# A change to a kernel

A Trainium2 kernel in raw Bass. Each change is traced through the code before it is run; then its result is given, and at the end why.

## The inputs

From the reference program:

~~~python
D_MODEL = 1024
BATCH = 1
SEQ = 1024
DEPTH = 1
D_MIX = 1024
HEAD_DIM = 64
BLOCK = 128
A_HEADS = 8
A_KV_HEADS = 2
A_REP = A_HEADS // A_KV_HEADS
A_WIDTH = A_HEADS * HEAD_DIM
WINDOW = 128
B_HEADS = 8
B_NOPE = 64
B_ROPE = 32
B_V = 64
B_WIDTH = B_HEADS * B_V
Q_LORA = 384
KV_LORA = 256
ROPE_BASE = 10000.0
EPS = 1e-6
IN_SIZES = (
    A_WIDTH,
    A_KV_HEADS * HEAD_DIM,
    A_KV_HEADS * HEAD_DIM,
    A_WIDTH,
    Q_LORA,
    KV_LORA,
    B_ROPE,
    B_WIDTH,
)
IN_COLS = int(sum(IN_SIZES))
kernel_name = "hymba_swa_sink_alibi_mla_encoder"
_drawn_inputs = setup_inputs
def setup_inputs(seed: int = 0) -> dict:
    key = jax.random.key(seed)
    ks = jax.random.split(key, 12)
    f32 = jnp.float32
    x = jax.random.normal(ks[0], (BATCH, SEQ, D_MODEL), f32)
    norm_mix = 1.0 + 0.01 * jax.random.normal(ks[1], (DEPTH, D_MODEL), f32)
    w_in = jax.random.normal(ks[2], (DEPTH, D_MODEL, IN_COLS), f32) * D_MODEL ** -0.5
    attn_sink = 0.5 * jax.random.normal(ks[3], (DEPTH, A_HEADS), f32)
    q_a_norm = 1.0 + 0.01 * jax.random.normal(ks[4], (DEPTH, Q_LORA), f32)
    w_uq = jax.random.normal(ks[5], (DEPTH, Q_LORA, B_HEADS * (B_NOPE + B_ROPE)), f32) * Q_LORA ** -0.5
    kv_a_norm = 1.0 + 0.01 * jax.random.normal(ks[6], (DEPTH, KV_LORA), f32)
    w_ukv = jax.random.normal(ks[7], (DEPTH, KV_LORA, B_HEADS * (B_NOPE + B_V)), f32) * KV_LORA ** -0.5
    w_out = jax.random.normal(ks[8], (DEPTH, D_MIX, D_MODEL), f32) * D_MIX ** -0.5
    final_norm = 1.0 + 0.01 * jax.random.normal(ks[9], (D_MODEL,), f32)
    return {"x": x, "norm_mix": norm_mix, "w_in": w_in, "attn_sink": attn_sink,
            "q_a_norm": q_a_norm, "w_uq": w_uq, "kv_a_norm": kv_a_norm, "w_ukv": w_ukv,
            "w_out": w_out, "final_norm": final_norm}
def setup_inputs(seed=0):
    import zlib
    import numpy as np
    out = dict(_drawn_inputs(seed))
    spreads = {}
    factors = {'norm_mix': 8.0, 'attn_sink': 8.0, 'q_a_norm': 8.0, 'kv_a_norm': 8.0, 'final_norm': 5.694}
    for name, (base, spread) in spreads.items():
        noise = np.random.default_rng([zlib.crc32(name.encode()), seed]).standard_normal(out[name].shape)
        drawn = base * np.exp(spread * noise) if base else spread * noise
        out[name] = __import__('jax').numpy.asarray(drawn.astype(out[name].dtype))
    for name, factor in factors.items():
        out[name] = (out[name] * factor).astype(out[name].dtype)
    return out
~~~

## The kernel

This version passes the check below. Parts that the changes do not touch are left out, as marked.

~~~python
from contextlib import ExitStack
import numpy as np
import concourse.bass as bass
from concourse import mybir
F32 = mybir.dt.float32
F32R = mybir.dt.float32r
ALU = mybir.AluOpType
ACT = mybir.ActivationFunctionType
AX = mybir.AxisListType
P = 128
SEQ = 1024
D = 1024
NT = SEQ // P
KT = D // P
HALF = 512
HEADS = 8
HD = 64
GROUPS = 2
REP = HEADS // GROUPS
ROPE = 32
HR = ROPE // 2
QK = HD + ROPE
# ... lines 23 to 28 left out
B_SCALE = QK ** -0.5
# ... lines 30 to 34 left out
GB = KR + ROPE
NA = P + QL
NW = NA + KVL + ROPE
BASE = 16512
POOL_HEADS = (3, 2, 2) + (3,) * 13
SLOPE = [2.0 ** -(h + 1) for h in range(HEADS)]
def f(ap):
    return ap.bitcast(F32)
def encoder(nc, x, norm_mix, w_in, attn_sink, q_a_norm, w_uq, kv_a_norm, w_ukv, w_out, final_norm,
            rope_nat, rope_q, dist, out):
    q_scr = nc.dram_tensor("q_nope_scratch", [HEADS * HD, SEQ], F32, kind="Internal").ap()
    qr_scr = nc.dram_tensor("q_rope_scratch", [2, P, SEQ], F32, kind="Internal").ap()
    k_scr = nc.dram_tensor("k_nope_scratch", [HEADS * HD, SEQ], F32, kind="Internal").ap()
    kr_scr = nc.dram_tensor("k_rope_scratch", [ROPE, SEQ], F32, kind="Internal").ap()
    t_scr = nc.dram_tensor("t_scratch", [2, 4, HALF, HALF], F32, kind="Internal").ap()
    v_scr = nc.dram_tensor("v_scratch", [SEQ, HEADS * HD], F32, kind="Internal").ap()
    with ExitStack() as ctx:
        def sem(name):
            return ctx.enter_context(nc.semaphore(name))
        def at(name, kb, shape, dt=F32):
            return nc.alloc_sbuf_tensor_at(name, shape, dt, offset=BASE + int(kb * 1024))
        ident = at("ident", 0, [P, P])
        stat = at("stat", 0.5, [P, 96])
        sinkb = at("sinkb", 0.875, [P, HEADS])
        nsink = at("nsink", 0.90625, [P, HEADS])
        hT_hi = at("hT_hi", 1, [P, KT, SEQ], F32R)
        hT_lo = at("hT_lo", 33, [P, KT, SEQ], F32R)
# ... lines 62 to 71 left out
        kr_n = at("kr_n", 152, [P, NT, ROPE])
        kr_r = at("kr_r", 153, [P, NT, ROPE])
        kr_t = at("kr_t", 154, [P, 4, NT, HR])
        r_nat = at("r_nat", 156, [P, 2, NT, HR])
        vA = at("vA", 157, [P, NT, GROUPS, P], F32R)
        latT_hi = at("latT_hi", 165, [P, LT, SEQ], F32R)
        latT_lo = at("latT_lo", 185, [P, LT, SEQ], F32R)
        uq_raw = at("uq_raw", 115, [P, QLT, HEADS, QK])
        uq_hi = at("uq_hi", 124.5, [P, QLT, 6, P], F32R)
        uq_lo = at("uq_lo", 133.5, [P, QLT, 6, P], F32R)
        ukv_raw = at("ukv_raw", 65, [P, KVLT, HEADS, P])
        uk_hi = at("uk_hi", 73, [P, KVLT, HEADS, HD], F32R)
        uk_lo = at("uk_lo", 77, [P, KVLT, HEADS, HD], F32R)
        uv_hi = at("uv_hi", 81, [P, KVLT, HEADS, HD], F32R)
        uv_lo = at("uv_lo", 85, [P, KVLT, HEADS, HD], F32R)
        stage = at("stage", 89, [P, 4, HALF])
        r_tmp = at("r_tmp", 97, [P, 4, HALF])
        r_q = at("r_q", 105, [P, 2, SEQ])
        q_st = at("q_st", 65, [P, HEADS, SEQ], F32R)
        k_hi2 = at("k_hi2", 97, [P, GROUPS, SEQ], F32R)
        k_lo2 = at("k_lo2", 105, [P, GROUPS, SEQ], F32R)
# ... lines 93 to 97 left out
        p_w = at("p_w", 142, [P, 2, REP, 3 * P])
# ... lines 99 to 101 left out
        Y = at("Y", 165, [P, KT, SEQ])
# ... lines 103 to 108 left out
        q_1 = at("q_1", 65, [P, 2, SEQ], F32R)
        q_2 = at("q_2", 73, [P, 2, SEQ], F32R)
        k_1 = at("k_1", 81, [P, 2, SEQ], F32R)
        k_2 = at("k_2", 89, [P, 2, SEQ], F32R)
# ... lines 113 to 120 stand in the diff
        k_raw = at("k_raw", 119, [P, SEQ])
        vB = at("vB", 124.5, [P, 2, NT, P], F32R)
        p_b = at("p_b", 148.5, [P, 4, SEQ])
        wo_raw = at("wo_raw", 132.5, [P, 4, HALF])
# ... lines 125 to 172 left out
        s_wh, s_wr = sem("w_hi_ready"), sem("w_ready")
        s_gh, s_g, s_ga, s_ge = sem("last_gated_half"), sem("gated_done"), sem("gated_act"), sem("gated_evacuated")
        s_ws, s_wm, s_wnm, s_we, s_wrd, s_wp = (sem(n) for n in (
            "w_scores", "w_max", "w_negmax", "w_exp", "w_recip", "w_probs_pool"))
        s_wpd = sem("w_probs_dve")
        s_wT, s_wTh, s_wTl, s_wpv, s_wol, s_wo, s_wy = (sem(n) for n in (
# ... lines 179 to 185 stand in the diff
            "b_scores", "b_negmax", "b_exp", "b_recip", "b_probs"))
        s_bT, s_bTh, s_bTl, s_bpv, s_bol, s_bo, s_by = (sem(n) for n in (
            "b_transposed", "b_pT_hi", "b_pT_lo", "b_pv", "b_o_lo", "b_o", "b_y"))
        s_woi = [sem(f"wo_in{i}") for i in range(4)]
# ... lines 190 to 216 left out
        def wait_all_stored(eng):
            for i in range(4):
                eng.wait_ge(s_st[i], 16 * len(range(i, len(UP), 4)))
        M_COLS = [KA] + [QA + P * i for i in range(4)] + [GA + P * i for i in range(4)] \
            + [GB + P * i for i in range(4)]
        NM = len(M_COLS)
        N_WIN_JOB = 2 * (NM - 5)
# ... lines 224 to 232 left out
        W_UNITS = NT * GROUPS
        W_FIRST = [sum(len(w_keys(v)) for v in range(u)) for u in range(W_UNITS + 1)]
# ... lines 235 to 251 left out
        QUARTERS = (slice(0, HALF // 2), slice(HALF // 2, HALF))
        def first_half(t):
            return 0 if t >= 4 else 1
        B_UNITS = HEADS * NT
# ... lines 256 to 260 left out
        def _(sp):
# ... lines 262 to 292 left out
            sp.dma_start(uq_raw[:, :, :, :],
                         w_uq.rearrange("(k p) (h c) -> p k h c", p=P, c=QK)).then_inc(s_uqi, 16)
# ... lines 295 to 298 left out
            def load_w(m):
                if m >= 2:
                    sp.wait_ge(s_wr, m - 1)
# ... lines 302 to 308 left out
            for j, (kind, t, h) in enumerate(UP):
                wait_up_copied(sp, j)
                src, cols = stage[:, j % 4, :], slice(h * HALF, (h + 1) * HALF)
                if kind == "r":
                    dst = qr_scr[t, :, cols]
                elif kind == "q":
                    dst = q_scr[t * P:(t + 1) * P, cols]
                elif kind == "kr":
                    dst, src = kr_scr[:, cols], stage[0:ROPE, j % 4, :]
                elif kind == "k":
                    dst = k_scr[t * P:(t + 1) * P, cols]
                else:
                    dst = v_scr[t * P:(t + 1) * P, :]
# ... lines 322 to 347 left out
            store_wt(1)
            load_w(7)
            load_wt(3)
# ... lines 351 to 382 stand in the diff
                    sp.wait_ge(s_sp, 2 * (h - 1))
# ... lines 384 to 401 stand in the diff
            for k in range(4):
                sp.dma_start(wo_raw[:, k, :], w_out[k * P:(k + 1) * P, 0:HALF]).then_inc(s_woi[k], 16)
            sp.wait_ge(s_sp2, HEADS)
# ... lines 405 to 436 left out
            for i, t in enumerate(OUT_ORDER):
                for half, done in ((0, s_on0), (1, s_on1)):
# ... lines 439 to 441 left out
                    sp.wait_ge(done, i + 1)
# ... lines 443 to 446 left out
        def _(pool):
            def split(raw, hi, lo, done_hi, n_hi, done):
                nc.gpsimd.tensor_scalar(hi, raw, 1.0, 1.0, ALU.mult, ALU.mult).then_inc(done_hi, 1)
                pool.wait_ge(done_hi, n_hi)
                last = nc.gpsimd.tensor_tensor(lo, raw, f(hi), ALU.subtract)
                if done is not None:
                    last.then_inc(done, 1)
                return last
# ... lines 455 to 458 left out
            for k in range(KT):
                pool.wait_ge(s_wnh, k + 1)
                for w0, w1 in ((0, NA), (NA, NW)):
                    nc.gpsimd.tensor_tensor(wn_lo[:, k, w0:w1], wn_raw[:, k % 3, w0:w1], f(wn_hi[:, k, w0:w1]),
                                            ALU.subtract).then_inc(s_wnr, 1)
            pool.wait_ge(s_uqi, 16)
            pool.wait_ge(s_xT, 2 * NT)
            for part in range(2):
                for k in range(QLT):
                    for dst, c, w in ((slice(0, 4), 0, HD), (4, HD, HR), (5, HD + HR, HR)):
# ... lines 469 to 474 left out
                        if part == 0:
                            last = nc.gpsimd.tensor_scalar(hi, raw, 1.0, 1.0, ALU.mult, ALU.mult)
                        else:
                            last = nc.gpsimd.tensor_tensor(lo, raw, f(hi), ALU.subtract)
# ... lines 479 to 482 left out
            for part in range(2):
                for k in range(KVLT):
                    for hi, lo, c in ((uk_hi, uk_lo, 0), (uv_hi, uv_lo, HD)):
                        raw = ukv_raw[:, k, :, c:c + HD]
                        if part == 0:
                            last = nc.gpsimd.tensor_scalar(hi[:, k, :, :], raw, 1.0, 1.0, ALU.mult, ALU.mult)
                        else:
                            last = nc.gpsimd.tensor_tensor(lo[:, k, :, :], raw, f(hi[:, k, :, :]), ALU.subtract)
# ... lines 491 to 493 left out
            def split_w(m):
# ... lines 495 to 497 left out
                else:
                    pool.wait_ge(s_g, 2 * (m - 1))
                split(w_raw[:, m % 2, :, :], w_hi[:, m % 2, :, :], w_lo[:, m % 2, :, :], s_wh, m + 1, s_wr)
            def probs_w(u):
                pool.wait_ge(s_wrd, u + 1)
                w = len(w_keys(u)) * P
                for r in range(POOL_HEADS[u]):
                    nc.gpsimd.tensor_scalar(p_w[:, u % 2, r, 0:w], p_w[:, u % 2, r, 0:w], w_col(5, u)[:, r:r + 1],
                                            0.5, ALU.mult, ALU.mult).then_inc(s_wp, 1)
            def gate_w(u):
# ... lines 508 to 514 left out
                nc.gpsimd.tensor_tensor(y, y, o_w[:, u % 2, :, :], ALU.mult).then_inc(s_wy, 1)
            def sums_wt(k):
# ... lines 517 to 521 left out
                t1, t2, t3, t4 = (wt_sum[:, i, :] for i in range(4))
                nc.gpsimd.tensor_tensor(t1, b12, b11, ALU.subtract).then_inc(s_wts, 1)
                nc.gpsimd.tensor_tensor(t3, b22, b12, ALU.subtract).then_inc(s_wts, 1)
                pool.wait_ge(s_wts, 4 * k + 1)
# ... lines 526 to 556 stand in the diff
                elif i < 6:
                    c = slice((i - 1) % 3 * HALF, ((i - 1) % 3 + 1) * HALF)
                    if i < 3:
                        raw, hi, lo = q_raw[:, c], q_h[:, c], q_1[0:QK, hp, c]
                    else:
                        raw, hi, lo = k_raw[0:HD, c], k_1[0:HD, hp, c], k_2[0:HD, hp, c]
                    if i in (1, 4):
                        pool.wait_ge(s_sph, 2 * (h - 1) + 1 + (i == 4))
                    last = nc.gpsimd.tensor_tensor(lo, raw, f(hi), ALU.subtract)
                    if i in (2, 5):
# ... lines 567 to 572 stand in the diff
                    raw = v_raw[:, :, h * HD:(h + 1) * HD]
                    split(raw, vB[:, 1 - hp, :, 0:HD], vB[:, 1 - hp, :, HD:P], s_sph2, h + 1, s_sp2)
            def probs_b(U):
                pool.wait_ge(s_br, U + 1)
                nc.gpsimd.tensor_scalar(p_b[:, (U + 1) % 4, :], p_b[:, (U + 1) % 4, :], r_b[:, U % 4:U % 4 + 1], 0.5,
                                        ALU.mult, ALU.mult).then_inc(s_bp, 1)
            def gate_b(j, c):
                pool.wait_ge(s_bo, 4 * j + c + 3)
                if j == 0 and c == 0:
                    pool.wait_ge(s_ge, 2 * NM)
                y = Y[:, 4 + j, c * HALF:(c + 1) * HALF]
                nc.gpsimd.tensor_tensor(y, y, o_b[:, c, :], ALU.mult).then_inc(s_by, 1)
            def first_b_hi(k):
                pool.wait_ge(s_woi[k], 16)
                nc.gpsimd.tensor_scalar(SETS[0][2][k][:, :], B11[k], 1.0, 1.0, ALU.mult, ALU.mult).then_inc(s_bh1, 1)
            def first_b_lo(k):
                pool.wait_ge(s_bh1, k + 1)
                nc.gpsimd.tensor_tensor(SETS[0][3][k][:, :], B11[k], f(SETS[0][2][k][:, :]), ALU.subtract)
            def first_a_lo(k):
                pool.wait_ge(s_ah, k + 1)
                nc.gpsimd.tensor_tensor(SETS[0][1][k][:, :], A11[k], f(SETS[0][0][k][:, :]),
                                        ALU.subtract).then_inc(s_al1, 1)
            def b_lo(i, k, raw, n):
                hi, lo = SETS[SET_OF[i]][2][k], SETS[SET_OF[i]][3][k]
                pool.wait_ge(s_bh, n + k + 1)
                nc.gpsimd.tensor_tensor(lo[:, :], raw[k], f(hi[:, :]), ALU.subtract).then_inc(s_bl, 1)
            for U in range(B_UNITS + 8):
                if U < B_UNITS:
                    probs_b(U)
                if U // NT + 1 < HEADS:
                    split_piece(U // NT + 1, U % NT)
                G = (U - 10) // 4
# ... lines 605 to 626 left out
            nc.gpsimd.tensor_tensor(near_g[:, :], acc(3, 1), g_fin[:, HALF:D], ALU.mult).then_inc(s_ogain, 1)
        @block.scalar
        def _(act):
            def h_hi(t):
                for a in range(2):
                    act.wait_ge(s_xT, 2 * t + a + 1)
                    nc.scalar.activation(hT_hi[:, 4 * a:4 * a + 4, t * P:(t + 1) * P],
                                         ps[:, a, :].rearrange("p (k c) -> p k c", c=P),
                                         ACT.Copy).then_inc(s_hhi, 1)
# ... lines 636 to 650 left out
            def wn_hi_k(k):
                act.wait_ge(s_wn[k % 3], 32 * (k // 3 + 1))
                nc.scalar.activation(wn_hi[:, k, :], wn_raw[:, k % 3, :], ACT.Copy).then_inc(s_wnh, 1)
            def keep_g(a):
                act.wait_ge(s_xn, a + 3)
                nc.scalar.activation(g_mix[:, a * HALF:(a + 1) * HALF], ps[:, 6 + a, :],
                                     ACT.Copy).then_inc(s_gmix, 1)
            def lat_hi(t):
# ... lines 659 to 661 left out
                nc.scalar.activation(latT_hi[:, 4, t * P:(t + 1) * P], ps[:, 1, 0:P],
                                     ACT.Copy).then_inc(s_lhi, 1)
# ... lines 664 to 711 left out
            for j, (kind, t, h) in enumerate(UP):
# ... lines 713 to 717 left out
                n = ROPE if kind == "kr" else P
                if kind == "q":
                    nc.scalar.activation(stage[:, j % 4, :], ps[:, UP_BANK[j % 8], :], ACT.Copy,
                                         scale=B_SCALE).then_inc(s_upa, 1)
                else:
                    nc.scalar.activation(stage[0:n, j % 4, :], ps[0:n, UP_BANK[j % 8], :],
                                         ACT.Copy).then_inc(s_upa, 1)
            def evac_g(g):
                m, cols, bank = g // 2, slice(g % 2 * HALF, (g % 2 + 1) * HALF), g_bank(g)
                act.wait_ge(s_g, g + 1)
                if m == 0:
                    wait_all_stored(act)
                    for q in range(GROUPS):
                        for half in (0, HD):
                            last = nc.scalar.activation(k_hi2[half:half + HD, q, cols],
                                                        ps[HD * q:HD * (q + 1), bank, :], ACT.Copy)
                elif m < 5:
                    for q in range(2):
                        h = 2 * (m - 1) + q
                        last = nc.scalar.activation(q_st[0:HD, h, cols], ps[HD * q:HD * (q + 1), bank, :],
                                                    ACT.Copy, scale=-A_SCALE / SLOPE[h])
# ... lines 739 to 741 left out
            def exp_w(u, r):
                w = len(w_keys(u)) * P
                act.wait_ge(s_wm, REP * u + r + 1)
# ... lines 745 to 750 left out
            def pT_w_hi(c):
                act.wait_ge(s_wT, c + 1)
                if c >= 2:
                    act.wait_ge(s_wpv, c - 1)
                nc.scalar.activation(pT_wh[:, c % 2, :], ps[:, 4 + c % 2, :], ACT.Copy).then_inc(s_wTh, 1)
            def o_w_lo(u):
                act.wait_ge(s_wpv, W_FIRST[u + 1])
                if u >= 1:
                    act.wait_ge(s_wo, u)
                nc.scalar.activation(ol_w[:, :], ps[HD:P, 7, :], ACT.Copy).then_inc(s_wol, 1)
            def hi_wt(k):
                act.wait_ge(s_wts, 4 * (k + 1))
                for i in range(4):
                    if k >= 1:
                        act.wait_ge(s_wto[i], 32 * k)
                    nc.scalar.activation(wt_hi[:, i, :], wt_sum[:, i, :], ACT.Copy).then_inc(s_wth, 1)
            for g in range(N_WIN_JOB):
# ... lines 768 to 779 stand in the diff
                if s >= 2:
                    o_w_lo(s - 2)
# ... lines 782 to 788 stand in the diff
                        exp_w(s, 1 + i)
                if live:
                    for r in range(1 + len(keys[:2]), REP):
# ... lines 792 to 797 left out
            o_w_lo(W_UNITS - 1)
            def exp_b(U):
# ... lines 800 to 802 left out
                elif U == 0:
                    act.wait_ge(s_wpv, W_FIRST[W_UNITS])
# ... lines 805 to 808 left out
            def pT_b_hi(U, a):
                act.wait_ge(s_bT, 2 * U + a + 1)
                G = U // 4
                if U in (0, 4) and a == 0:
                    act.wait_ge(s_gh, 1) if U == 0 else act.wait_ge(s_g, 2 * NM)
                if U % 4 == 0 and a == 0 and G >= 2:
                    act.wait_ge(s_bpv, G - 1)
                nc.scalar.activation(pT_hi[:, 1 - G % 2, 4 * a:4 * a + 4, U % 4 * P:(U % 4 + 1) * P],
                                     ps[:, 4 + a, :].rearrange("p (k c) -> p k c", c=P),
                                     ACT.Copy).then_inc(s_bTh, 1)
            def o_b_lo(G):
# ... lines 820 to 822 left out
                nc.scalar.activation(ol_b[:, :], ps[HD:P, 7 - G % 2, :], ACT.Copy).then_inc(s_bol, 1)
            def a_hi(i, k, raw):
                nc.scalar.activation(SETS[SET_OF[i]][0][k][:, :], raw[k], ACT.Copy).then_inc(s_ah, 1)
            def b_hi(i, k, raw):
                nc.scalar.activation(SETS[SET_OF[i]][2][k][:, :], raw[k], ACT.Copy).then_inc(s_bh, 1)
            for U in range(0, B_UNITS, 2):
# ... lines 829 to 833 left out
                if U >= 2:
                    pT_b_hi(U - 2, 1)
                    pT_b_hi(U - 1, 0)
# ... lines 837 to 846 stand in the diff
                    act.wait_ge(s_wy, W_UNITS)
                    act.wait_ge(s_bs, B_UNITS - NT)
                    a_hi(P1, 0, A11)
# ... lines 850 to 867 left out
            act.wait_ge(s_by, HEADS)
# ... lines 869 to 886 left out
            for i, t in enumerate(OUT_ORDER):
# ... lines 888 to 909 left out
                nc.scalar.activation(acc(t, c), gained, ACT.Copy, scale=rstd[:, i:i + 1]).then_inc(s_on0, 1)
# ... lines 911 to 913 left out
        def _(dve):
# ... lines 915 to 919 left out
            def h_lo(t):
                for a in range(2):
                    dve.wait_ge(s_hhi, 2 * t + a + 1)
                    nc.vector.tensor_tensor(hT_lo[:, 4 * a:4 * a + 4, t * P:(t + 1) * P],
                                            ps[:, a, :].rearrange("p (k c) -> p k c", c=P),
                                            f(hT_hi[:, 4 * a:4 * a + 4, t * P:(t + 1) * P]),
                                            ALU.subtract).then_inc(s_hT, 1)
            def norm_x(t):
# ... lines 928 to 940 left out
                for a in range(2):
# ... lines 942 to 948 left out
                    nc.vector.scalar_tensor_tensor(out=x_n[:, t % 2, cols], in0=x_in[:, t % 2, cols],
                                                   scalar=rstd[:, t:t + 1], in1=gain, op0=ALU.mult,
                                                   op1=ALU.mult).then_inc(s_xn, 1)
            def lat_lo(t):
# ... lines 953 to 956 left out
                nc.vector.tensor_tensor(latT_lo[:, 4, cols], ps[:, 1, 0:P], f(latT_hi[:, 4, cols]),
                                        ALU.subtract).then_inc(s_latT, 1)
            def lat_norm(t):
# ... lines 960 to 976 left out
                nc.vector.scalar_tensor_tensor(out=lat[:, t % 2, QL:QL + KVL], in0=ps[:, b, 0:KVL],
                                               scalar=lrstd[:, 1:2], in1=g_lat[:, QL:QL + KVL],
                                               op0=ALU.mult, op1=ALU.mult).then_inc(s_lat, 1)
# ... lines 980 to 1005 left out
            for j, (kind, t, h) in enumerate(UP):
                if kind == "r" and t == 1:
# ... lines 1008 to 1014 left out
                    for i, (a, b) in enumerate(((x1, cos), (x2, sin), (x1, sin), (x2, cos))):
                        last = nc.vector.tensor_tensor(r_tmp[:, i, :], a, b, ALU.mult)
                    link(last)
                    nc.vector.tensor_tensor(stage[:, (j - 1) % 4, :], r_tmp[:, 0, :], r_tmp[:, 1, :],
                                            ALU.subtract)
# ... lines 1020 to 1025 left out
            def evac_g(g):
                m, cols, bank = g // 2, slice(g % 2 * HALF, (g % 2 + 1) * HALF), g_bank(g)
                dve.wait_ge(s_ga, g + 1)
                if m == 0:
                    for q in range(GROUPS):
                        for half in (0, HD):
                            last = nc.vector.tensor_tensor(k_lo2[half:half + HD, q, cols],
                                                           ps[HD * q:HD * (q + 1), bank, :],
                                                           f(k_hi2[half:half + HD, q, cols]), ALU.subtract)
                elif m < 5:
                    for q in range(2):
                        h = 2 * (m - 1) + q
                        last = nc.vector.scalar_tensor_tensor(
                            out=q_st[HD:P, h, cols], in0=ps[HD * q:HD * (q + 1), bank, :],
                            scalar=-A_SCALE / SLOPE[h], in1=f(q_st[0:HD, h, cols]), op0=ALU.mult,
                            op1=ALU.subtract)
                else:
                    last = nc.vector.scalar_tensor_tensor(out=Y[:, m - 5, cols], in0=Y[:, m - 5, cols],
                                                          scalar=1.0, in1=ps[:, bank, :], op0=ALU.add,
                                                          op1=ALU.mult)
                last.then_inc(s_ge, 1)
            def max_w(u, r):
                n, g, keys = u // GROUPS, u % GROUPS, w_keys(u)
                c0, w = (keys[0] - (n - 1)) * P, len(keys) * P
                h = REP * g + r
                if u >= 2 and r == 0:
                    dve.wait_ge(s_wT, W_FIRST[u - 1])
                dve.wait_ge(s_ws, REP * u + r + 1)
                nc.vector.tensor_tensor_reduce(out=p_w[:, u % 2, r, 0:w], in0=distb[:, c0:c0 + w],
                                               in1=ps[:, r, 0:w], scale=SLOPE[h],
                                               scalar=nsink[:, h:h + 1], op0=ALU.add, op1=ALU.min,
                                               accum_out=w_col(0, u)[:, r:r + 1]).then_inc(s_wm, 1)
            def sink_w(u):
                g = u % GROUPS
                dve.wait_ge(s_wm, REP * (u + 1))
                nc.vector.tensor_tensor(w_col(2, u), w_col(0, u), nsink[:, REP * g:REP * (g + 1)],
                                        ALU.subtract).then_inc(s_wnm, 1)
# ... lines 1063 to 1066 left out
            def probs_w(u):
                dve.wait_ge(s_wrd, u + 1)
                w = len(w_keys(u)) * P
                for r in range(POOL_HEADS[u], REP):
                    last = nc.vector.tensor_scalar(p_w[:, u % 2, r, 0:w], p_w[:, u % 2, r, 0:w],
                                                   w_col(5, u)[:, r:r + 1], 0.5, ALU.mult, ALU.mult)
                last.then_inc(s_wpd, 1)
            def pT_w_lo(c):
                dve.wait_ge(s_wTh, c + 1)
                nc.vector.tensor_tensor(pT_wl[:, c % 2, :], ps[:, 4 + c % 2, :], f(pT_wh[:, c % 2, :]),
                                        ALU.subtract).then_inc(s_wTl, 1)
# ... lines 1078 to 1086 left out
            def lo_wt(k):
                for i in range(4):
# ... lines 1089 to 1091 left out
                    nc.vector.tensor_tensor(wt_lo[:, i, :], wt_sum[:, i, :], f(wt_hi[:, i, :]),
                                            ALU.subtract).then_inc(s_wtl, 1)
# ... lines 1094 to 1096 left out
                    lo_wt(WT_PARTS.index(g))
            dve.wait_ge(s_dist, 16)
            dve.wait_ge(s_sink, 16)
            link(nc.vector.tensor_scalar(nsink[:, :], sinkb[:, :], -1.0, None, ALU.mult))
# ... lines 1101 to 1106 stand in the diff
                if live:
                    max_w(s, 0)
                if s >= 2:
                    o_w_sum(s - 2)
# ... lines 1111 to 1121 left out
                    pT_w_lo(keys[1])
                if live:
                    recip_w(s)
                for c in keys[2:]:
# ... lines 1126 to 1131 stand in the diff
            def max_b(U):
                dve.wait_ge(s_bs, U + 1)
                b = 2 * (U % 2)
                nc.vector.tensor_reduce(nm_b[:, U % 4:U % 4 + 1], ps[:, b:b + 2, :].rearrange("p b c -> p (b c)"),
# ... lines 1136 to 1139 left out
            def pT_b_lo(U, a):
                dve.wait_ge(s_bTh, 2 * U + a + 1)
                at_ = (slice(None), 1 - U // 4 % 2, slice(4 * a, 4 * a + 4), slice(U % 4 * P, (U % 4 + 1) * P))
                nc.vector.tensor_tensor(pT_lo[at_], ps[:, 4 + a, :].rearrange("p (k c) -> p k c", c=P),
                                        f(pT_hi[at_]), ALU.subtract).then_inc(s_bTl, 1)
# ... lines 1145 to 1151 left out
            def a_lo(i, k, raw):
                hi, lo = SETS[SET_OF[i]][0][k], SETS[SET_OF[i]][1][k]
                dve.wait_ge(s_ah, 4 * i + k + 1)
                nc.vector.tensor_tensor(lo[:, :], raw[k], f(hi[:, :]), ALU.subtract).then_inc(s_al, 1)
            for U in range(0, B_UNITS, 2):
# ... lines 1157 to 1162 left out
                    pT_b_lo(U - 2, 1)
                    pT_b_lo(U - 1, 0)
                if U >= 10 and (U - 10) % 4 == 0:
                    o_b_sum((U - 10) // 4)
# ... lines 1167 to 1176 stand in the diff
                if U < B_UNITS + 2:
                    pT_b_lo(U - 2, 0)
                    pT_b_lo(U - 2, 1)
                if (U - 9) % 4 == 0:
                    o_b_sum((U - 9) // 4)
                if U == B_UNITS + 2:
                    dve.wait_ge(s_bpv, B_GROUPS - 1)
                    dve.wait_ge(s_wy, W_UNITS)
                    for k in range(4):
                        nc.vector.tensor_tensor(S3[k], A11[k], A21[k], ALU.subtract).then_inc(s_S3, 1)
# ... lines 1187 to 1195 left out
            for k in range(4):
                dve.wait_ge(s_S1, k + 1)
                nc.vector.tensor_tensor(S2[k], S1[k], A11[k], ALU.subtract).then_inc(s_S2, 1)
# ... lines 1199 to 1212 left out
            for k in range(4):
                dve.wait_ge(s_al, 8)
                nc.vector.tensor_tensor(S4[k], A12[k], S2[k], ALU.subtract).then_inc(s_S4, 1)
# ... lines 1216 to 1237 left out
            def norm_out(i):
                t = OUT_ORDER[i]
                c = first_half(t)
                near, far = (slice(a * HALF, (a + 1) * HALF) for a in (c, 1 - c))
# ... lines 1242 to 1245 left out
                nc.vector.tensor_tensor(acc(t, c), acc(t, c), g_fin[:, near], ALU.mult).then_inc(s_ogain, 1)
# ... lines 1247 to 1249 left out
                nc.vector.scalar_tensor_tensor(out=acc(t, 1 - c), in0=acc(t, 1 - c), scalar=rstd[:, i:i + 1],
                                               in1=g_fin[:, far], op0=ALU.mult, op1=ALU.mult).then_inc(s_on1, 1)
# ... lines 1252 to 1263 left out
            nc.vector.tensor_tensor(far_g[:, :], far[:, QUARTERS[0]], g_fin[:, QUARTERS[0]],
                                    ALU.mult).then_inc(s_ofar, 1)
# ... lines 1266 to 1273 left out
            nc.vector.tensor_scalar(far[:, QUARTERS[0]], far_g[:, :], rstd[:, 7:8], None,
                                    ALU.mult).then_inc(s_on1, 1)
        @block.tensor
        def _(pe):
# ... lines 1278 to 1368 left out
            for j, (kind, t, h) in enumerate(UP):
# ... lines 1370 to 1391 left out
                elif kind == "kr":
                    for i in range(4):
                        last = nc.tensor.transpose(o[0:ROPE, i * P:(i + 1) * P], kr_r[:, 4 * h + i, :], ident[:, :])
# ... lines 1395 to 1399 left out
                else:
                    toks = slice(t * P, (t + 1) * P)
# ... lines 1402 to 1406 left out
            def gated_last(ks):
                m, cols = NM - 1, slice(HALF, SEQ)
                for k in ks:
                    if k == 4:
                        pe.wait_ge(s_wr, NM)
                        pe.wait_ge(s_ge, 2 * NM - 1)
                    last = three(ps[:, 6, :], w_hi[:, m % 2, k, :], w_lo[:, m % 2, k, :],
                                 hT_hi[:, k, cols], hT_lo[:, k, cols], k == 4, k == 3)
                    if k == 3:
                        last.then_inc(s_g, 1)
                if 7 in ks:
                    last.then_inc(s_gh, 1)
            def gated(g, ks):
                m, cols = g // 2, slice(g % 2 * HALF, (g % 2 + 1) * HALF)
                if ks[0] == 0:
                    pe.wait_ge(s_wr, m + 1)
# ... lines 1423 to 1429 left out
                if ks[-1] == KT - 1:
                    last.then_inc(s_g, 1)
            def scores_w(u):
# ... lines 1433 to 1436 left out
                for r in range(REP):
                    if u >= 1:
                        pe.wait_ge(s_wm, REP * (u - 1) + r + 1)
                    q = q_st[:, REP * g + r, n * P:(n + 1) * P]
                    nc.tensor.matmul(ps[:, r, 0:w], q, k_hi2[:, g, k0:k0 + w], start=True, stop=False)
                    nc.tensor.matmul(ps[:, r, 0:w], q, k_lo2[:, g, k0:k0 + w], start=False,
                                     stop=True).then_inc(s_ws, 1)
            def turn_w(u, i):
                c = W_FIRST[u] + i
# ... lines 1446 to 1450 left out
                for r in range(REP):
                    last = nc.tensor.transpose(ps[:, 4 + c % 2, r * P:(r + 1) * P],
                                               p_w[:, u % 2, r, i * P:(i + 1) * P], ident[:, :])
                last.then_inc(s_wT, 1)
            def pv_w(u, i):
                c, keys = W_FIRST[u] + i, w_keys(u)
# ... lines 1457 to 1462 left out
                                 stop=(i == len(keys) - 1)).then_inc(s_wpv, 1)
            def full_b(U):
                h, t, hp = U // NT, U % NT, U // NT % 2
# ... lines 1466 to 1477 stand in the diff
                for c in range(2):
                    nc.tensor.matmul(ps[:, 2 * (U % 2) + c, :], q_1[:, hp, q], k_1[:, hp, c * HALF:(c + 1) * HALF],
                                     start=even, stop=False)
                if U == 0:
                    pe.wait_ge(s_h0k, 1)
                for c in range(2):
                    last = nc.tensor.matmul(ps[:, 2 * (U % 2) + c, :], q_2[:, hp, q],
                                            k_2[:, hp, c * HALF:(c + 1) * HALF], start=False, stop=not even)
                if not even:
                    last.then_inc(s_bs, 1)
            def rope_b(U):
# ... lines 1489 to 1494 stand in the diff
                                            start=(i >= 2), stop=(i < 2))
                last.then_inc(s_bs, 1)
            for g in range(N_WIN_JOB):
                gated(g, range(KT))
            for s in range(W_UNITS + 1):
                g, ks = beside(s)
                n = len(w_keys(s - 1)) if s >= 1 else 0
                if s < W_UNITS:
                    scores_w(s)
                if s == W_UNITS:
# ... lines 1505 to 1508 left out
                if 2 <= s < W_UNITS or s == 0:
# ... lines 1510 to 1518 left out
                if 2 <= s < W_UNITS or s == 0:
# ... lines 1520 to 1526 left out
            pe.wait_ge(s_wm, REP * W_UNITS)
# ... lines 1528 to 1530 left out
            def turn_b(U, a):
# ... lines 1532 to 1535 left out
                else:
                    pe.wait_ge(s_wTl, W_FIRST[W_UNITS])
# ... lines 1538 to 1541 left out
            def pv_b(G, part):
                hp = G // 2 % 2
                if part == 0:
                    pe.wait_ge(s_sp2, G // 2 + 1)
                    pe.wait_ge(s_bTl, 8 * (G + 1))
                    if G >= 2:
                        pe.wait_ge(s_bo, G - 1)
                    elif G == 0:
                        pe.wait_ge(s_wo, W_UNITS)
                    else:
                        pe.wait_ge(s_ge, 2 * NM)
                for k in (2 * part, 2 * part + 1):
                    o = ps[:, 7 - G % 2, :]
                    nc.tensor.matmul(o, vB[:, 1 - hp, k, :], pT_hi[:, 1 - G % 2, k, :], start=(k == 0), stop=False)
                    last = nc.tensor.matmul(o, vB[:, 1 - hp, k, :], pT_lo[:, 1 - G % 2, k, :], start=False,
                                            stop=(k == NT - 1))
                if part == 3:
                    last.then_inc(s_bpv, 1)
            def product(i, ks, tiles, bank0, first, cut=slice(0, HALF)):
                ah, al, bh, bl = SETS[SET_OF[i]]
                for k in ks:
# ... lines 1563 to 1572 left out
                            pe.wait_ge(s_bl, 4 * (i - P3) + k + 1)
                    for t in tiles:
                        cols = slice(t * P, (t + 1) * P)
                        last = three(ps[:, bank0 + t, cut], ah[k][:, cols], al[k][:, cols], bh[k][:, cut], bl[k][:, cut],
# ... lines 1577 to 1583 stand in the diff
                full_b(U)
                rope_b(U)
# ... lines 1586 to 1599 stand in the diff
                    pe.wait_ge(s_be, U - 1)
                    product(P1, range(1), range(2 * (U - B_UNITS), 2 * (U - B_UNITS) + 2), 0, True)
                if U == B_UNITS + 2:
                    product(P1, range(1, 2), range(4), 0, True)
# ... lines 1604 to 1606 left out
                pv_b((U - 6) // 4, (U - 6) % 4)
# ... lines 1608 to 1630 left out
def _constants():
    pos = np.arange(SEQ, dtype=np.float32)
    inv = np.float32(10000.0) ** (-np.arange(0, ROPE, 2, dtype=np.float32) / np.float32(ROPE))
    ang = pos[:, None] * inv[None, :]
    cs = np.stack([np.cos(ang), np.sin(ang)]).astype(np.float32)
    nat = cs.reshape(2, NT, P, HR).transpose(2, 0, 1, 3)
    q = np.tile(cs.transpose(0, 2, 1), (1, HEADS, 1)).transpose(1, 0, 2)
# ... lines 1638 to 1643 left out
def kernel(**inputs):
# ... lines 1645 to 1657 left out
    out = nc.dram_tensor("out", (SEQ, D), F32, kind="ExternalOutput").ap()
    encoder(nc, out=out, **args)
    r = _run(nc, [arrays], core_ids=[0])
    return r.results[0]["out"].reshape(1, SEQ, D)
~~~

## The check

Each version is built for the chip and then run in the instruction-level simulator with its race detector on. The run must end, and the outputs must be finite and agree with the reference within bounds. A version can fail by a data race, a semaphore race, a deadlock, NaN or inf, wrong values, a read of memory that it has not written, or a refusal by the build. The simulator fills memory that was never written with NaN and refuses most reads of bytes that still belong to an earlier tile. The race detector takes semaphore waits and drains, with what follows from them, as order. Queue order serves between TensorE's matmuls and transposes, except in the row-tile case below; on another engine it does not order a compute instruction's write after an earlier compute instruction's read, whatever the distance. It also counts as data races, when nothing orders them, two engines on one PSUM bank and 32-partition quadrant, reads included; two matmuls from different row tiles of one tiling mode into one bank and quadrant; and two Pool instructions in which different Q7 cores both read or both write the same 16 partitions, the cores being counted from each operand's start partition. A wait on an engine's compute instruction covers its earlier compute instructions. Most reads of SBUF or PSUM bytes last written under another tensor's name are refused, padding included.

## Change 1, to the kernel above

~~~diff
--- before.py
+++ after.py
@@ -113,8 +113,7 @@
         q_c = [at(f"q_c{i}", kb, [P, HALF], F32R) for i, kb in enumerate((140.5, 201))]
         k_c = at("k_c", 205, [P, HALF], F32R)
         q_h = at("q_h", 142.5, [QK, SEQ], F32R)
-        kc_raw = at("kc_raw", 115, [P, HALF])
-        kc_hi = at("kc_hi", 117, [P, HALF], F32R)
+        kc_hi = at("kc_hi", 123, [P, HALF // 2], F32R)
         v_raw = at("v_raw", 97, [P, NT, HEADS * HD])
         ol_b = at("ol_b", 113, [HD, HALF])
         q_raw = at("q_raw", 115, [QK, SEQ])
@@ -179,7 +178,10 @@
             "w_transposed", "w_pT_hi", "w_pT_lo", "w_pv", "w_o_lo", "w_o", "w_y"))
         s_kci, s_kch, s_kc = sem("k_c_in"), sem("k_c_hi"), sem("k_c_ready")
         s_dup, s_k1c = sem("q_k_rows_copied"), sem("k_rope_copied")
-        s_h0, s_h0q, s_h0k = sem("head0_hi"), sem("head0_q_split"), sem("head0_k_split")
+        s_dup0, s_dupc0 = sem("head0_rows_copied"), sem("head0_q_c_copied")
+        s_h0, s_h0kh, s_h0q, s_h0k = (
+            sem("head0_q_hi"), sem("head0_k_hi"), sem("head0_q_split"), sem("head0_k_split"))
+        s_v0 = sem("v_head0_in")
         s_vr, s_krl, s_qki = sem("v_raw_in"), sem("k_rope_in"), sem("qk_raw_in")
         s_sph, s_sph2, s_sp, s_sp2 = sem("qk_hi_split"), sem("v_hi_split"), sem("qk_split"), sem("v_split")
         s_bs, s_bm, s_be, s_br, s_bp = (sem(n) for n in (
@@ -351,32 +353,50 @@
             store_wt(2)
             load_w(8)
             store_wt(3)
+            wait_all_stored(sp)
+            for i in range(4):
+                c = slice(i % 2 * HALF, (i % 2 + 1) * HALF)
+                sp.dma_start(f(k_c[i * ROPE:(i + 1) * ROPE, :]), kr_scr[:, c]).then_inc(s_kci, 16)
             for m in range(9, NM):
                 load_w(m)
-            wait_all_stored(sp)
-            sp.wait_ge(s_wr, NM)
-            for i in range(4):
-                c = slice(i % 2 * HALF, (i % 2 + 1) * HALF)
-                sp.dma_start(kc_raw[i * ROPE:(i + 1) * ROPE, :], kr_scr[:, c]).then_inc(s_kci, 16)
+            sp.wait_ge(s_wr, NM - 1)
             for i in range(2):
                 sp.dma_start(k_raw[HD + i * ROPE:QK + i * ROPE, :], kr_scr).then_inc(s_krl, 16)
+            def load_k(h):
+                sp.dma_start(k_raw[0:HD, :], k_scr[h * HD:(h + 1) * HD, :]).then_inc(s_qki, 16)
+            def load_q(h):
+                sp.dma_start(q_raw[0:HD, :], q_scr[h * HD:(h + 1) * HD, :]).then_inc(s_qki, 16)
+                for i in range(2):
+                    sp.dma_start(q_raw[HD + i * HR:HD + (i + 1) * HR, :],
+                                 qr_scr[i, h * HR:(h + 1) * HR, :]).then_inc(s_qki, 16)
+            load_k(0)
+            sp.wait_ge(s_wr, NM)
+            load_q(0)
+            v_all = v_scr.rearrange("(t p) c -> p t c", p=P)
+            sp.wait_ge(s_ws, REP * W_UNITS)
+            sp.dma_start(v_raw[:, :, 0:HD], v_all[:, :, 0:HD]).then_inc(s_v0, 16)
+            sp.wait_ge(s_h0kh, 1)
+            sp.dma_start(f(k_2[HD:P, 0, :]), f(k_1[0:HD, 0, :])).then_inc(s_dup0, 16)
+            sp.wait_ge(s_h0, 1)
+            sp.dma_start(f(q_1[QK:P, 0, :]), f(q_h[HD:QK, :])).then_inc(s_dup0, 16)
+            for i in range(2):
+                sp.dma_start(f(q_2[i * HD:(i + 1) * HD, 0, :]), f(q_h[0:HD, :])).then_inc(s_dup0, 16)
+            def copy_q_c(h, done):
+                for i in range(4):
+                    tiles = f(q_h[HD:QK, :]).rearrange("p (a b c) -> p a b c", b=2, c=P)[:, :, i // 2, :]
+                    sp.dma_start(f(q_c[h % 2][i * ROPE:(i + 1) * ROPE, :]).rearrange("p (a c) -> p a c", c=P),
+                                 tiles).then_inc(done, 16)
+            sp.wait_ge(s_wm, REP * W_UNITS)
+            copy_q_c(0, s_dupc0)
+            sp.dma_start(f(k_1[HD:P, 1, :]), f(k_1[HD:P, 0, :])).then_inc(s_k1c, 16)
             def copy_rows(h):
                 hp = h % 2
-                if h == 0:
-                    sp.wait_ge(s_h0, 1)
-                else:
-                    sp.wait_ge(s_sph, 2 * h - 1)
+                sp.wait_ge(s_sph, 2 * h - 1)
                 sp.dma_start(f(q_1[QK:P, hp, :]), f(q_h[HD:QK, :])).then_inc(s_dup, 16)
                 for i in range(2):
                     sp.dma_start(f(q_2[i * HD:(i + 1) * HD, hp, :]), f(q_h[0:HD, :])).then_inc(s_dup, 16)
-                for i in range(4):
-                    tiles = f(q_h[HD:QK, :]).rearrange("p (a b c) -> p a b c", b=2, c=P)[:, :, i // 2, :]
-                    sp.dma_start(f(q_c[hp][i * ROPE:(i + 1) * ROPE, :]).rearrange("p (a c) -> p a c", c=P),
-                                 tiles).then_inc(s_dup, 16)
-                if h == 0:
-                    sp.wait_ge(s_h0, 2)
-                else:
-                    sp.wait_ge(s_sph, 2 * h)
+                copy_q_c(h, s_dup)
+                sp.wait_ge(s_sph, 2 * h)
                 sp.dma_start(f(k_2[HD:P, hp, :]), f(k_1[0:HD, hp, :])).then_inc(s_dup, 16)
             def load_qk(h):
                 if h >= 2:
@@ -384,18 +404,12 @@
                 elif h == 1:
                     sp.wait_ge(s_h0q, 1)
                     sp.wait_ge(s_h0k, 1)
-                sp.dma_start(q_raw[0:HD, :], q_scr[h * HD:(h + 1) * HD, :]).then_inc(s_qki, 16)
-                for i in range(2):
-                    sp.dma_start(q_raw[HD + i * HR:HD + (i + 1) * HR, :],
-                                 qr_scr[i, h * HR:(h + 1) * HR, :]).then_inc(s_qki, 16)
-                sp.dma_start(k_raw[0:HD, :], k_scr[h * HD:(h + 1) * HD, :]).then_inc(s_qki, 16)
-            sp.wait_ge(s_kc, 1)
-            load_qk(0)
-            copy_rows(0)
-            sp.dma_start(f(k_1[HD:P, 1, :]), f(k_1[HD:P, 0, :])).then_inc(s_k1c, 16)
-            sp.wait_ge(s_ws, REP * W_UNITS)
-            sp.dma_start(v_raw[:, :, :], v_scr.rearrange("(t p) c -> p t c", p=P)).then_inc(s_vr, 16)
-            for h in range(1, HEADS):
+                load_q(h)
+                load_k(h)
+            load_qk(1)
+            sp.dma_start(v_raw[:, :, HD:], v_all[:, :, HD:]).then_inc(s_vr, 16)
+            copy_rows(1)
+            for h in range(2, HEADS):
                 load_qk(h)
                 copy_rows(h)
             sp.wait_ge(s_ge, 2 * NM)
@@ -526,31 +540,50 @@
                 nc.gpsimd.tensor_tensor(t2, b22, t1, ALU.subtract).then_inc(s_wts, 1)
                 pool.wait_ge(s_wts, 4 * k + 3)
                 nc.gpsimd.tensor_tensor(t4, b21, t2, ALU.subtract).then_inc(s_wts, 1)
+            def head0_hi():
+                pool.wait_ge(s_qki, 64)
+                pool.wait_ge(s_krl, 32)
+                pool.wait_ge(s_ws, REP * W_UNITS)
+                nc.gpsimd.tensor_scalar(k_1[:, 0, :], k_raw[:, :], 1.0, 1.0, ALU.mult, ALU.mult).then_inc(s_h0kh, 1)
+                pool.wait_ge(s_wT, W_FIRST[W_UNITS - 1])
+                nc.gpsimd.tensor_scalar(q_h[:, :], q_raw[:, :], 1.0, 1.0, ALU.mult, ALU.mult).then_inc(s_h0, 1)
+                pool.wait_ge(s_h0kh, 1)
+            def head0_k_lo(c):
+                return nc.gpsimd.tensor_tensor(k_2[0:HD, 0, c], k_raw[0:HD, c], f(k_1[0:HD, 0, c]), ALU.subtract)
             for m in range(NM - 3):
                 split_w(m)
                 if m in WT_POOL:
                     sums_wt(WT_POOL.index(m))
             for s in range(W_UNITS + 2):
+                if s == W_UNITS - 1:
+                    head0_hi()
+                    head0_k_lo(slice(0, HALF))
                 if s < W_UNITS:
                     probs_w(s)
-                if s == W_UNITS:
-                    pool.wait_ge(s_h0, 2)
-                    nc.gpsimd.tensor_tensor(k_2[0:HD, 0, :], k_raw[0:HD, :], f(k_1[0:HD, 0, :]),
-                                            ALU.subtract).then_inc(s_h0k, 1)
                 if s >= 2:
                     gate_w(s - 2)
                 if s in (3, 7, 11):
                     split_w(NM - 3 + (s - 3) // 4)
-                if s == 13:
+                if s == W_UNITS - 1:
+                    head0_k_lo(slice(HALF, SEQ)).then_inc(s_h0k, 1)
+                if s == 9:
                     pool.wait_ge(s_kci, 64)
-                    split(kc_raw[:, :], kc_hi[:, :], k_c[:, :], s_kch, 1, s_kc)
+                    for i in range(2):
+                        c = slice(i * HALF // 2, (i + 1) * HALF // 2)
+                        if i:
+                            pool.wait_ge(s_kc, i)
+                        split(f(k_c[:, c]), kc_hi[:, :], k_c[:, c], s_kch, i + 1, s_kc)
             def split_piece(h, i):
                 hp = h % 2
                 if i in (0, 3):
                     raw, hi = (q_raw[:, :], q_h[:, :]) if i == 0 else (k_raw[0:HD, :], k_1[0:HD, hp, :])
                     if i == 0:
                         pool.wait_ge(s_qki, 64 * (h + 1))
-                        pool.wait_ge(s_dup, 128 * h)
+                        if h == 1:
+                            pool.wait_ge(s_dup0, 64)
+                            pool.wait_ge(s_dupc0, 64)
+                        else:
+                            pool.wait_ge(s_dup, 128 * (h - 1))
                         if h >= 2:
                             pool.wait_ge(s_bs, NT * (h - 1))
                     nc.gpsimd.tensor_scalar(hi, raw, 1.0, 1.0, ALU.mult, ALU.mult).then_inc(s_sph, 1)
@@ -567,6 +600,7 @@
                         last.then_inc(s_sp, 1)
                 elif i == 7:
                     if h == 1:
+                        pool.wait_ge(s_vr, 16)
                         pool.wait_ge(s_sp2, 1)
                     if h >= 2:
                         pool.wait_ge(s_bpv, 2 * (h - 1))
@@ -768,12 +802,10 @@
                 evac_g(g)
                 if g in WT_PARTS:
                     hi_wt(WT_PARTS.index(g))
-            def head0_hi():
-                act.wait_ge(s_qki, 64)
-                act.wait_ge(s_krl, 32)
-                act.wait_ge(s_ws, REP * W_UNITS)
-                nc.scalar.activation(q_h[:, :], q_raw[:, :], ACT.Copy).then_inc(s_h0, 1)
-                nc.scalar.activation(k_1[:, 0, :], k_raw[:, :], ACT.Copy).then_inc(s_h0, 1)
+            def first_v_hi():
+                act.wait_ge(s_v0, 16)
+                act.wait_ge(s_g, 2 * NM - 2)
+                nc.scalar.activation(vB[:, 1, :, 0:HD], v_raw[:, :, 0:HD], ACT.Copy).then_inc(s_sph2, 1)
             for s in range(W_UNITS + 1):
                 keys = range(W_FIRST[s - 1], W_FIRST[s]) if s >= 1 else []
                 live = s < W_UNITS
@@ -782,7 +814,7 @@
                 if live:
                     exp_w(s, 0)
                 else:
-                    head0_hi()
+                    first_v_hi()
                 for i, c in enumerate(keys[:2]):
                     pT_w_hi(c)
                     if live:
@@ -837,10 +869,6 @@
                 exp_b(U + 1)
                 if U >= 2:
                     pT_b_hi(U - 1, 1)
-                if U == 0:
-                    act.wait_ge(s_vr, 16)
-                    act.wait_ge(s_g, 2 * NM - 2)
-                    nc.scalar.activation(vB[:, 1, :, 0:HD], v_raw[:, :, 0:HD], ACT.Copy).then_inc(s_sph2, 1)
                 if U == 4:
                     evac_g(2 * NM - 1)
                 if U == B_UNITS - 8:
@@ -1101,6 +1129,10 @@
             def head0_lo():
                 dve.wait_ge(s_h0, 1)
                 nc.vector.tensor_tensor(q_1[0:QK, 0, :], q_raw[:, :], f(q_h[:, :]), ALU.subtract).then_inc(s_h0q, 1)
+            def first_v_lo():
+                dve.wait_ge(s_sph2, 1)
+                nc.vector.tensor_tensor(vB[:, 1, :, HD:P], v_raw[:, :, 0:HD], f(vB[:, 1, :, 0:HD]),
+                                        ALU.subtract).then_inc(s_sp2, 1)
             for s in range(W_UNITS + 1):
                 keys = range(W_FIRST[s - 1], W_FIRST[s]) if s >= 1 else []
                 live = s < W_UNITS
@@ -1126,6 +1158,8 @@
                     pT_w_lo(c)
                 if live:
                     probs_w(s)
+                else:
+                    first_v_lo()
                 if s % 2 == 0:
                     evac_g(N_WIN_JOB + s // 2)
             o_w_sum(W_UNITS - 1)
@@ -1167,10 +1201,6 @@
                 recip_b(U + 1)
                 if U >= 2:
                     pT_b_lo(U - 1, 1)
-                if U == 0:
-                    dve.wait_ge(s_sph2, 1)
-                    nc.vector.tensor_tensor(vB[:, 1, :, HD:P], v_raw[:, :, 0:HD], f(vB[:, 1, :, 0:HD]),
-                                            ALU.subtract).then_inc(s_sp2, 1)
                 if U == 8:
                     evac_g(2 * NM - 1)
             for U in range(B_UNITS, B_UNITS + 7):
@@ -1466,12 +1496,13 @@
                 if t == 0:
                     if h == 0:
                         pe.wait_ge(s_h0q, 1)
-                        pe.wait_ge(s_h0, 2)
+                        pe.wait_ge(s_h0kh, 1)
+                        pe.wait_ge(s_dup0, 64)
                     else:
                         pe.wait_ge(s_sp, 2 * h)
+                        pe.wait_ge(s_dup, 128 * h)
                     if h == 1:
                         pe.wait_ge(s_k1c, 16)
-                    pe.wait_ge(s_dup, 128 * (h + 1))
                 if U >= 2:
                     pe.wait_ge(s_be, U - 1)
                 q, even = slice(t * P, (t + 1) * P), U % 2 == 0
@@ -1489,6 +1520,9 @@
                 t, hp = U % NT, U // NT % 2
                 if U >= 2:
                     pe.wait_ge(s_be, U)
+                else:
+                    pe.wait_ge(s_dupc0, 64)
+                    pe.wait_ge(s_kc, 2)
                 for i in range(4):
                     r = slice(i * ROPE, (i + 1) * ROPE)
                     last = nc.tensor.matmul(ps[:, i, :], q_c[hp][r, t // 2 * P:(t // 2 + 1) * P], k_c[r, :],
@@ -1577,7 +1611,7 @@
                                      first and k == 0, k == 3, not first)
                         if k == 3:
                             last.then_inc(s_pp, 1)
-            BESIDE_B = {2: ((4, 5), (6, 7), (0,), (1,)), 4: ((2,), (), (3,), ())}
+            BESIDE_B = {2: ((4, 5, 6), (7,), (), (0, 1)), 4: ((), (), (2,), (3,))}
             for U in range(2, B_UNITS, 2):
                 beside_b = BESIDE_B.get(U, ((),) * 4)
                 gated_last(beside_b[0])
@@ -1586,14 +1620,14 @@
                 gated_last(beside_b[1])
                 turn_b(U - 2, 0)
                 full_b(U + 1)
-                gated_last(beside_b[2])
                 turn_b(U - 2, 1)
                 if U >= 6:
                     pv_b((U - 6) // 4, (U - 6) % 4)
-                gated_last(beside_b[3])
+                gated_last(beside_b[2])
                 turn_b(U - 1, 0)
                 if U >= 6:
-                    pv_b((U - 5) // 4, (U - 5) % 4)
+                    pv_b((U - 6) // 4, (U - 5) % 4)
+                gated_last(beside_b[3])
                 turn_b(U - 1, 1)
             for U in range(B_UNITS, B_UNITS + 6):
                 if U < B_UNITS + 2:
~~~

### Trace

1. The diff, in its order.
 - Memory: `kc_raw` goes; `kc_hi` moves to 123 KiB and has 256 columns.
 - Semaphores: `s_dup0`, `s_dupc0`, `s_h0kh` and `s_v0` are new.
 - SP: `kr_scr` now lands directly in `k_c`, before `load_w(9)`. Head 0's K, Q, V loads and row copies are written out separately, and the rest of V is loaded after `load_qk(1)`.
 - Pool: takes `head0_hi`, two `head0_k_lo` halves, and the in-place `k_c` split at s=9. `split_piece` waits change for h=1 and h>=2.
 - ACT and DVE: `first_v_hi`/`first_v_lo` move to s=16.
 - PE: waits in `full_b` and `rope_b` change, `BESIDE_B` is redistributed, and one `pv_b` index changes.

2. Is `kc_hi` on free bytes? 256×4 = 1 KiB, so it covers 123..124. `k_raw` is 119..123 and `vB` starts at 124.5. `uq_raw` is 3·8·96·4 = 9 KiB, 115..124, and its readers are the up-projection splits earlier on Pool. `k_c` is 205..207, and `latT_lo` ends at 205. The places of `w_raw`, `distb` and the transform buffers are in lines left out. No printed tensor collides.

3. The early `k_c` load: `wait_all_stored(sp)` precedes it, so `kr_scr` has landed. Four DMAs give 64, and Pool at s=9 waits `s_kci` 64. SP issues them before `load_w(9)`, so they do not depend on Pool's s=9.

4. Can the in-place split lose data? For i=0, hi is `kc_hi`; `split` waits `s_kch` 1, then writes `k_c[:, 0:256]` as raw minus hi, element on element, and increments `s_kc` to 1. For i=1, `pool.wait_ge(s_kc, 1)` guards reuse of `kc_hi`; then `s_kch` 2, `s_kc` 2. `rope_b` waits `s_kc` 2. The values are the old ones.

5. Overwriting `w_raw`: NM = 13. Each `w_raw` slot holds 8·128·4 = 4 KiB. `k_raw` is filled after `s_wr` 12, so slabs up to m=11 are split; `q_raw` after 13. With slots at 115 and 119 this exactly frees m=11 (slot 1) and m=12 (slot 0). The base address is left out; the printed sizes and the old wait agree with it. Slab 12 is split at s=11, so SP does not depend on Pool's s=15.

6. `head0_hi` at s=15. `s_qki`: `load_k(0)` 16 + `load_q(0)` 48 = 64; `s_krl` 32. `k_1` slot 0 is 81..85, inside `q_st` (65..97), whose matmul readers end at `s_ws` 64, waited. `q_h` is 142.5..146.5, inside `p_w` slot 0 (142..148), last used by u=14. `pool.wait_ge(s_wT, W_FIRST[W_UNITS - 1])` means units 0..14 are transposed, with the ACT, DVE and Pool writes of that slot behind it. That closes the overwrite.

7. Does that wait deadlock, being ahead of `probs_w(15)` and `gate_w(13)`? The transposes of unit 14 are PE's work beside s=15, using the Pool result of s=14. DVE's `max_w(15)` and `o_w_sum(13)` need at most Pool work of s≤14: slot 1 of `o_w` is released by `gate_w(11)` at s=13. ACT's `exp_w(15)` works in slot 1. Nothing before turn 14 needs Pool's s=15. No cycle in the printed lines.

8. K lo: Pool waits `s_h0kh` 1 before reading `k_1`. The first half has no increment; the second increments `s_h0k`, which covers it. All operands start at partition 0, so each core keeps its partitions.

9. SP copies for head 0. `k_2[64:128]` follows `s_h0kh`; `q_1[96:128]` and the two `q_2` halves follow `s_h0`. `s_dup0` = 4·16 = 64. `q_c[0]` is 140.5..142.5; its last 0.5 KiB is `p_w` slot 0, covered through `s_h0`, and the rest follows `s_wm` 64, the end of the `distb` readers. `s_dupc0` = 64. The `k_1` slot 1 rope rows read slot 0 after `s_h0kh`, and PE waits `s_k1c`.

10. Later heads: `copy_rows` issues 1+2+4+1 = 8 DMAs, 128. Head 1 is now the first on `s_dup`, so PE's `128 * h` is 128 at h=1 and 896 at h=7. Pool's `128 * (h - 1)` at h=2 is head 1's total, at h=7 it is 768. At h=1 it takes `s_dup0` and `s_dupc0`. DVE's read of `q_h` is behind `s_h0q`, which SP waits before `load_qk(1)`, and `s_qki` 128 carries that to Pool. Q and K raw overwrites wait `s_h0q` and `s_h0k`. `rope_b(8)` follows `full_b(8)`, which has waited 128.

11. PE, U=0: `s_h0q` gives q lo, `s_h0kh` gives `k_1`, `s_dup0` the duplicated rows, `s_h0k` the rest of `k_2`. Rope waits `s_dupc0` and `s_kc` 2. No read lacks its writer.

12. V. `v_raw` covers 97..113, over `k_hi2`/`k_lo2`; `s_ws` 64 ends their readers. Columns 0..63 raise `s_v0`, read by ACT and DVE; columns 64..511 raise `s_vr`, and `split_piece(1, 7)` waits it. The later DMA is byte-disjoint from DVE's reads. `vB` slot 1 is 128.5..132.5. The retained `s_g` 24 means g=0..23 have finished, so m=11 has left an odd weight slot. DVE evacuates g=23 at s=14, so waiting at s=16 does not block.

13. `s_sph2` and `s_sp2`: ACT makes 1, DVE makes 1, and Pool's h=1 split waits `s_sp2` 1 before its own increments. No increments of two engines can swap. `pv_b(0)` still waits `s_sp2` 1.

14. `BESIDE_B`: the order is 4,5,6,7 then 0,1 at U=2 and 2, 3 at U=4; start at k==4, stop at k==3 remain valid. `s_gh` comes with k=7, before `turn_b(0, 0)`, which ACT needs with it. ACT's `evac_g(25)` at U=4 waits only for work issued before `turn_b(3, 1)`. Bank 6 is first used by `pv_b(1, 0)` at U=10, behind `s_ge` 26. Pool's overwrite of `vB` slot 0 for h=1 comes at U=7, after `s_br` 8, which follows PE's later scores, so `w_hi` is idle.

15. `(U - 6) // 4` against `(U - 5) // 4`, U even: U=6 gives 0,0; U=8 gives 0,0; U=10 gives 1,1. Identical.

16. The riskiest new access is Pool's `q_h` write over `p_w` slot 0, closed by the `s_wT` wait. The early `k_c` write at 205 and `kc_hi` at 123 rest partly on placements left out, the remaining doubt. The printed lines show no failure; the forecast is a pass.

Verdict before the run: it passes the check (chance of passing: 81 in 100).

### Result

The version passed the check. It also gave the right result on a Trainium2 chip.

## Why change 1 passed

A near version failed with a data race:

~~~text
RaceCondition: Single-core race (core 0)
WRITE(q_c0_106) without proper synchronization with prior op READ(distb_90) which is DVE instruction #454, but this WRITE is only synchronized with DVE instructions through #443. The current op is SDMA packets on HWDGE queue of SP (qSPDynamicHW) engines 0,1,2,3,4,5,6,7,8,9,10,11,12,13,14,15 (#130 on engine 0).
[cut]
~~~

From that version to this one:

~~~diff
--- before.py
+++ after.py
@@ -387,4 +387,5 @@
                     sp.dma_start(f(q_c[h % 2][i * ROPE:(i + 1) * ROPE, :]).rearrange("p (a c) -> p a c", c=P),
                                  tiles).then_inc(done, 16)
+            sp.wait_ge(s_wm, REP * W_UNITS)
             copy_q_c(0, s_dupc0)
             sp.dma_start(f(k_1[HD:P, 1, :]), f(k_1[HD:P, 0, :])).then_inc(s_k1c, 16)
~~~

The easiest place to break is the copy into `q_c[0]`, bytes 140.5 to 142.5 KiB. The message shows that this write meets DVE's `distb` reads; the offset of `distb` is not printed.

The change hands head 0's q_h split from ACT at s=16 to Pool at s=15. The old ACT `head0_hi` came after `exp_w(15, r)`, whose `act.wait_ge(s_wm, REP * u + r + 1)` reaches 64. So `s_h0` also carried the end of every `max_w`. Pool's version waits for `s_ws` 64 and `pool.wait_ge(s_wT, W_FIRST[W_UNITS - 1])`, which covers units 0 to 14. It does not cover `max_w(15, r)`, which still reads `distb`.

In the near version the last SP wait before `copy_q_c(0, s_dupc0)` was that `s_h0`, and no earlier SP wait covered `max_w(15, r)` either. Its message reports the write to `q_c0_106` ordered through DVE #443 while the `distb_90` read is #454; that #454 is a `max_w` of unit 15 is likely. The added `sp.wait_ge(s_wm, REP * W_UNITS)` waits for 16·4 = 64 increments, one per `max_w`, all from DVE. The rule, from the check's text, is that semaphore waits give order between engines, and a wait on an engine's compute instruction covers its earlier compute instructions.

The last 0.5 KiB of `q_c[0]` lies in `p_w` slot 0, which the `s_wT` wait behind `s_h0` covers.

The trace in hindsight. The forecast was right. Step 9 decided it: it put the `q_c[0]` write after `s_wm` 64, "the end of the `distb` readers", which is the order the near version lacked. 

Step 16 ranked the `q_h` write over `p_w` slot 0 as riskiest; the near run broke at `q_c[0]` instead, which step 9 had already closed. The trace did not say that the old ACT placement supplied the `s_wm` order.

Steps 2 and 5 rested on left-out placements of `w_raw` and others, and step 7 on left-out waits. The pass settles these for the simulator: no race, no refused read and no deadlock. The correct chip result is one run's evidence.

To carry over. When a split that releases a copy moves to another engine, list every wait the old engine had already passed, such as ACT's `s_wm` through `exp_w`, and check that each buffer under the copy's destination still has its last reader waited for.
